# A change to a kernel

A Trainium2 kernel in raw Bass. Each change is traced through the code before it is run; then its result is given, and at the end why.

## The inputs

From the reference program:

~~~python
D_MODEL = 2048
BATCH = 1
SEQ = 256
DEPTH = 1
HEAD_DIM = 64
N_MIX_HEADS = D_MODEL // HEAD_DIM
A_HEADS = 3 * N_MIX_HEADS // 8
B_GROUPS = N_MIX_HEADS // 4
C_HEADS = N_MIX_HEADS - A_HEADS - B_GROUPS
A_WIDTH = A_HEADS * HEAD_DIM
B_WIDTH = B_GROUPS * HEAD_DIM
C_WIDTH = C_HEADS * HEAD_DIM
D_MIX = A_WIDTH + B_WIDTH + C_WIDTH
DILATED_PATTERNS = ((128, 1), (512, 4), (2048, 16))
BLOCK = 128
REL_BUCKETS = 32
REL_MAX_DISTANCE = 2048
CHUNK = 128
W_LORA = 64
A_LORA = 64
G_LORA = 256
C_LORA = W_LORA + A_LORA + G_LORA
C_IN_COLS = 3 * C_WIDTH + C_LORA
RWKV_GN_EPS = 64e-5
MEM_TOKENS = 256
MEM_HEADS = 4
MEM_HEAD_DIM = 128
MEM_INNER = MEM_HEADS * MEM_HEAD_DIM
D_FF = 5632
CONV_WIDTH = 3
IN_COLS = 3 * A_WIDTH + 2 * B_WIDTH + C_IN_COLS
NORM_EPS = 1e-6
NEG_INF = -1e30
DEPTH_2 = 2
GRID_W = 64
CTX_LEN = 256
D_MIX_2 = D_MODEL
D_CONV = D_MIX_2 // 4
D_ATTN = D_MIX_2 // 2
D_POOL = D_MIX_2 // 4
N_HEADS = 8
V_DIM = D_ATTN // N_HEADS
QK_DIM = V_DIM // 2
def setup_inputs(seed=0):
    out = dict(first_inputs(seed))
    for name, value in second_inputs(seed + 1).items():
        if name != "x":
            out[name + "_2"] = value
    return out
def setup_inputs(seed=0):
    import zlib
    import numpy as np
    out = dict(_drawn_inputs(seed))
    spreads = {}
    factors = {'rwkv_a0': 2.91,
     'rwkv_k_k': 38.327,
     'rwkv_ln_bias': 8.0,
     'ffn_conv_b': 6.769,
     'ctx_2': 4.477,
     'c_ctx_2': 2.921,
     'lam_q1_2': 8.0,
     'lam_k1_2': 8.0,
     'lam_q2_2': 64.0,
     'lam_k2_2': 64.0,
     'subln_g_2': 57.28,
     'pool_scale_2': 46.123}
    for name, (base, spread) in spreads.items():
        noise = np.random.default_rng([zlib.crc32(name.encode()), seed]).standard_normal(out[name].shape)
        drawn = base * np.exp(spread * noise) if base else spread * noise
        out[name] = jnp.asarray(drawn.astype(out[name].dtype))
    for name, factor in factors.items():
        out[name] = (out[name] * factor).astype(out[name].dtype)
    return out
~~~

## The kernel

This version passes the check below. Parts that the changes do not touch are left out, as marked.

~~~python
import math
from contextlib import ExitStack
import numpy as np
import concourse.bass as bass
from concourse import mybir
F32 = mybir.dt.float32
F32R = mybir.dt.float32r
ACT = mybir.ActivationFunctionType
ALU = mybir.AluOpType
AX = mybir.AxisListType
P = 128
T = 256
D = 2048
KC = D // P
HEAD = 64
A_TILES, B_TILES, C_TILES = 6, 4, 6
A_HEADS = 12
FF = 5632
FT = FF // P
MEM_HEADS = 4
SLOTS = 4
SLOT = KC * P
DOWN = FT // 4
RMS1_EPS, GN_EPS, RMS2_EPS, LN2_EPS = 1e-6, 64e-5, 1e-5, 1e-5
ALPHA = (2 * 2) ** 0.25
# ... lines 26 to 28 left out
TURN = [piece for m in range(4) for piece in [("mod", 4 * m + k) for k in range(4)] + [("in1", m)]]
# ... lines 30 to 49 stand in the diff
def conv_tile(n):
# ... lines 51 to 55 left out
GATE_TILES = [("a", h) for h in range(8)]
# ... lines 57 to 62 stand in the diff
for _layer in range(2):
    FREED.append([])
    for _j, (_kind, _) in enumerate(BESIDE[_layer]):
# ... lines 66 to 78 left out
for _name, _n in VECS:
# ... lines 80 to 101 left out
    scaled = np.log(np.maximum(dd, 1) / 16) / np.log(2048 / 16)
# ... lines 103 to 124 left out
        lo, hi = np.clip(tok - w // 2, 0, T), np.clip(tok + w - w // 2, 0, T)
# ... lines 126 to 129 left out
def build(nc, d):
    with ExitStack() as ctx:
        def sem(name):
            return ctx.enter_context(nc.semaphore(name))
# ... lines 134 to 137 left out
        class Memory:
            def __init__(self, stack, suffix, dtype):
                self.parts, start = [], 0
                for name, n in AREAS:
                    self.parts.append((start, start + n, stack.enter_context(nc.sbuf_tensor(name + suffix, [P, n], dtype))))
# ... lines 143 to 152 left out
        bk = [ctx.enter_context(nc.psum_tensor(f"bank{i}", [P, 512], F32)) for i in range(8)]
# ... lines 154 to 164 left out
        X_AT = whole.at
# ... lines 166 to 169 left out
        X, H, Y = ([tiles(a[:, s * KC * T:(s + 1) * KC * T]) for s in range(2)] for a in (x_all, h_all, y_all))
        H2 = h_all.rearrange("p (s t n) -> p t s n", s=2, n=T)
        X2 = x_all.rearrange("p (s t n) -> p t s n", s=2, n=T)
        Y2 = y_all.rearrange("p (s t n) -> p t s n", s=2, n=T)
        Z = tiles(z_all)
        HI_AT = whole.at
        whole.take(2 * SLOT)
        w_hi = [arena_r[:, HI_AT + i * SLOT:HI_AT + (i + 1) * SLOT] for i in range(2)]
        w_lo = [arena_r[:, i * SLOT:(i + 1) * SLOT] for i in range(SLOTS)]
        class Split:
            def __init__(self, full, hi, lo):
                def view(mem, start, streams):
                    a = mem[:, start:start + streams * KC * T]
                    return a.rearrange("p (s t n) -> p t s n", s=streams, n=T)
                (f_at, n), (h_at, _), (l_at, _) = full, hi, lo
                self.full, self.hi, self.lo = view(arena, f_at, n), view(arena_r, h_at, n), view(arena_r, l_at, n)
                self.hi_f = self.hi.bitcast(F32)
        kbase = whole.take(2 * P + 8)
        ident, ones, mod_sel = kbase[:, 0:P], kbase[:, P:2 * P], kbase[:, 2 * P:2 * P + 8]
        vecs = whole.take(NV)
        def vec(name):
            o, n = VOFF[name]
            return vecs[:, o:o + n]
        MOD = whole.take(96 * 2).rearrange("p (t s) -> p t s", s=2)
        lam = whole.take(16)
        stat = whole.take(512)
# ... lines 196 to 199 left out
        gemm_done, gemm_free = sem("gemm_done"), sem("gemm_free")
        sq_ready, sum_ready, var_ready, std_ready = (
            sem(n) for n in ("sq_ready", "sum_ready", "var_ready", "std_ready"))
        w_high, w_split, rhs_made, rhs_high, rhs_split = (
            sem(n) for n in ("w_high", "w_split", "rhs_made", "rhs_high", "rhs_split"))
# ... lines 205 to 207 left out
        def S(name):
            if name not in named:
                named[name] = sem(name)
            return named[name]
# ... lines 212 to 234 left out
        def at(view, i):
# ... lines 236 to 238 left out
        X0_AT, X1_AT, H0_AT, H1_AT, Y0_AT, Y1_AT = (X_AT + i * KC * T for i in range(6))
        Z28_AT = Z_AT + 28 * T
# ... lines 241 to 247 stand in the diff
        RHS["out21"].hi_f = RHS["out21"].hi.bitcast(F32)
        a1 = Area(H1_AT, KC * T)
# ... lines 250 to 255 left out
        g_line = h1.take(384)
# ... lines 257 to 299 left out
        ACT_FIRST = (0, 16, 32, FT)
# ... lines 301 to 306 left out
        Z5 = tiles(z_all, 512)
# ... lines 308 to 334 left out
        def _(sp):
            sp.dma_start(kbase, d["k_base"]).then_inc(S("base_loaded"), 16)
            for q in range(4):
                c = slice(q * KC * T // 4, (q + 1) * KC * T // 4)
# ... lines 339 to 345 stand in the diff
                    k = s - SLAB0[name]
                    if 0 <= k < ns:
# ... lines 348 to 353 left out
            def in_turn(kind, n, i):
                src, k = (d["w_in"], i * 4 + (23 + n)) if kind == "in1" else (d["w_mod"], i * 16 + n)
# ... lines 356 to 361 stand in the diff
                sp.dma_start(slot[k % SLOTS], d["w_in"][k, :, :]).then_inc(w_in_slot[k % SLOTS], 16)
            for kind, n in TURN:
                if kind == "in1":
                    sp.wait_ge(gemm_done, 23 + n)
# ... lines 366 to 370 left out
            with sp.Fori(0, 5) as i:
                for kind, n in TURN:
                    if kind == "in1":
                        sp.wait_ge(gemm_done, i * 4 + (23 + 4 + n))
                    else:
                        sp.wait_ge(S("mod_read"), i * 16 + (16 + n - SLOTS + 1))
                    in_turn(kind, n, i + 1)
# ... lines 378 to 384 stand in the diff
                                 src[at, :, :].rearrange("a p n -> p (a n)") if not isinstance(at, int) else src[at, :, :]
                                 ).then_inc(w_in_slot[(s0 + k) % SLOTS], 16)
# ... lines 387 to 392 left out
                full = (ns - SLOTS) // SLOTS
                if full >= 2:
                    with sp.Fori(0, full) as i:
                        for j in range(SLOTS):
                            done, count, per_turn = used(s0 + j)
                            sp.wait_ge(done, i * per_turn + count)
                            load(j, bass.ds(i * SLOTS + (SLOTS + off + j), 1))
                else:
                    full = 0
# ... lines 402 to 408 stand in the diff
        @block.gpsimd
# ... lines 410 to 415 stand in the diff
            load(sgu_w, d["sgu_w"], "sgu_loaded")
# ... lines 417 to 423 stand in the diff
            pool.wait_ge(S("line_stored"), 16)
            pool.wait_ge(gemm_done, TILE0["in1"] + 23)
# ... lines 426 to 455 left out
        def _(pe):
# ... lines 457 to 474 left out
            def colsum4(buf, width, bank):
                if all_sums[0]:
                    pe.wait_ge(S("sum_read"), all_sums[0] - (bank == 6))
                all_sums[0] += 1
                sums[0] += 4
                for k in range(KC):
                    if k % 4 == 0:
                        pe.wait_ge(sq_ready, sums[0] - 3 + k // 4)
                    part_sum(buf, width, bank, k)
                finish_sum(width, bank)
# ... lines 485 to 493 left out
            def part_sum(buf, width, bank, k):
                m = k % 4
# ... lines 496 to 505 stand in the diff
                def tile(j, i):
                    s = s0 + j
                    pe.wait_ge(w_in_slot[s % SLOTS], (i + (s // SLOTS + 1)) * 16)
# ... lines 509 to 550 left out
            def begin(name):
                rhs = RHS[name]
                order = [4 * q + m for q in OUT_ORDER for m in range(4)]
                for part in (order[0:3 * KC // 4], order[3 * KC // 4:]):
                    for j in range(2):
# ... lines 556 to 559 left out
                        for k in part:
# ... lines 561 to 563 left out
                            for m, (w, x) in enumerate(((w_hi[p % 2], rhs.hi), (w_hi[p % 2], rhs.lo), (w_lo[s % SLOTS], rhs.hi))):
                                last = mm(bk[t % 2][:, 0:rhs.hi.shape[2] * T], w[:, c], x[:, k],
# ... lines 566 to 579 stand in the diff
                    if kind == "in1":
                        bank = bk[(23 + n) % 2]
# ... lines 582 to 890 left out
                tiles_summed("out1", group, out1_sq)
            finish_sum(T, 7)
            memory = memory_tiles("kvb")
# ... lines 894 to 1025 left out
            def turned2(layer, t):
# ... lines 1027 to 1034 left out
                else:
# ... lines 1036 to 1038 left out
                        pe.wait_ge(S("v_token"), 8 * layer + t - 17)
# ... lines 1040 to 1045 stand in the diff
                    for comp in range(2):
                        rows = slice(64 * comp, 64 * comp + 64)
# ... lines 1048 to 1095 left out
            for layer in range(2):
                name = f"in2{layer}"
                for t in range(24):
                    if layer == 0:
# ... lines 1100 to 1103 left out
                        else:
                            if t == 12:
# ... lines 1106 to 1136 stand in the diff
                act.wait_ge(w_in_slot[s % SLOTS], (i * turn + (s // SLOTS + 1)) * 16)
                for half in (slice(0, n // 2), slice(n // 2, n)):
                    act.copy(w_hi[p % 2][:, half], slot[s % SLOTS][:, half]).then_inc(w_high, 1)
            def rhs_highs(name, quarters=range(4)):
                r = RHS[name]
                for q in quarters:
                    if name == "out20":
                        act.wait_ge(rhs_made, RHS0[name] + 1)
                    elif name == "out21" and q == OUT_ORDER[3]:
                        act.wait_ge(S("gated"), 16)
                    elif name != "out21":
                        act.wait_ge(rhs_made, RHS0[name] + (OUT1_ORDER.index(q) if name == "out1" else q) + 1)
                    act.copy(r.hi[:, 4 * q:4 * q + 4], r.full[:, 4 * q:4 * q + 4]).then_inc(rhs_high, 1)
# ... lines 1150 to 1181 left out
            def squares_of_x(add_norms):
                for q in range(4):
# ... lines 1184 to 1188 left out
                    f(H[0][:, c], X[0][:, c], ACT.Square).then_inc(sq_ready, 1)
            squares_of_x(0)
            root()
# ... lines 1192 to 1198 stand in the diff
                f(lora[0][0:64, :], Z[0:64, 44, :], ACT.Tanh)
# ... lines 1200 to 1202 left out
            evac("in1", lambda t: at(Z, t + 3) if isinstance(t, int) and t >= 21 else at(Z, t + 26), n=23,
                 between={22: lora_inputs})
# ... lines 1205 to 1459 left out
            for layer in range(2):
                name, w = f"in2{layer}", 512 // (layer + 1)
                ns = 2 - layer
                def z_to(o, width):
                    return lambda t: at(Z5[:, :, 0:width], t + o)
# ... lines 1465 to 1473 left out
                def beside2(j):
# ... lines 1475 to 1497 left out
                    if j == 30:
                        act.wait_ge(S("beside_dve"), 8 * (layer + 1))
# ... lines 1500 to 1507 stand in the diff
                    act.wait_ge(S("down_used"), 3 * 16)
# ... lines 1509 to 1511 left out
                    for q in range(4):
                        c = slice(4 * q, 4 * q + 4)
                        act.wait_ge(x_ready, 8 + q + 1)
                        for k in range(4 * q, 4 * q + 4):
                            last = f(H[0][:, k, :], X[0][:, k, :], ACT.Identity, scale=MOD[:, 16 + k, 0:1], bias=MOD[:, k, 0:1])
                        last.then_inc(rhs_made, 1)
# ... lines 1518 to 1530 stand in the diff
                        act.copy(RHS["in20_late"].hi[:, k:k + 2], RHS["in20"].hi[:, k:k + 2]).then_inc(S("hi_moved"), 1)
# ... lines 1532 to 1536 left out
                for step, (n, sd, h, keys, own) in enumerate(todo):
# ... lines 1538 to 1558 left out
                    f(own.t1, own.t1, ACT.Sqrt).then_inc(S("d_std"), 1)
                    for m in range(layer, PER[layer] - 1):
                        beside2(j + m)
# ... lines 1562 to 1573 stand in the diff
            step = Chain(dve, dve_step)
            counts = {"sum": 0, "std": 0}
            def stt(out, in0, scalar, in1, op0=ALU.mult, op1=ALU.mult):
                return v.scalar_tensor_tensor(out, in0, scalar, in1, op0, op1)
            def tt(out, in0, in1, op=ALU.mult):
                return v.tensor_tensor(out, in0, in1, op)
            def ts(out, in0, s1, s2=None, op0=ALU.mult, op1=ALU.add):
                if s2 is None:
                    return v.tensor_scalar(out, in0, s1, None, op0)
                return v.tensor_scalar(out, in0, s1, s2, op0, op1)
            def wait_sum():
# ... lines 1585 to 1603 stand in the diff
            def normed(dst, src, gain, n):
# ... lines 1605 to 1611 left out
            def low(name, t, i=0, halves=(0, 1)):
                s, p = SLAB0[name] + t, SPLIT0[name] + t
                n, turn = (DOWN * P, 16) if name == "down" else (SLOT, 8)
                for m in halves:
                    half = slice(m * n // 2, (m + 1) * n // 2)
                    dve.wait_ge(w_high, i * turn + (2 * p + m + 1))
                    last = tt(w_lo[s % SLOTS][:, half], slot[s % SLOTS][:, half], w_hi[p % 2].bitcast(F32)[:, half], ALU.subtract)
                if m:
                    last.then_inc(w_split, 1)
            def lows(name, first, n):
                turns(dve, n, lambda j, i: low(name, first + j, i))
            def rhs_low(name, q):
                r, c = RHS[name], slice(4 * q, 4 * q + 4)
                order = OUT_ORDER if name in ("out20", "out21") else OUT1_ORDER if name == "out1" else range(4)
                dve.wait_ge(rhs_high, RHS0[name] + order.index(q) + 1)
                tt(r.lo[:, c], r.full[:, c], r.hi_f[:, c], ALU.subtract).then_inc(rhs_split, 1)
            def rhs_made_and_split(name, make):
                for q in range(4):
                    make(q).then_inc(rhs_made, 1)
                    if q:
                        rhs_low(name, q - 1)
                rhs_low(name, 3)
            def norm_quarter(dst, src, gain):
                return lambda q: normed(dst[:, 4 * q:4 * q + 4], src[:, 4 * q:4 * q + 4], gain[:, 4 * q:4 * q + 4], 4)
            def gains(n):
# ... lines 1637 to 1650 stand in the diff
                init = 0.8 - 0.6 * math.exp(-0.3 * layer)
                step(ts(lam[:, 10 + layer:11 + layer], lam[:, 8 + layer:9 + layer], -1.0, -init))
# ... lines 1653 to 1687 left out
                    dve.sem_inc(S("sum_read"), 1)
# ... lines 1689 to 1731 left out
                    dve.sem_inc(S("sum_read"), 1)
                    step(v.reciprocal(stat[:, 0:T], stat[:, 0:T]))
                    normed(Z[:, 22:26], Z[:, 22:26], vec("gsn"), B_TILES).then_inc(S("g_normed"), 1)
                def gated(half):
                    dve.wait_ge(S("mixed"), half + 1)
                    for c in (2 * half, 2 * half + 1):
                        y = Y[0][:, 6 + c, :]
                        m = bk[6][:, (c % 2) * T:(c % 2 + 1) * T].rearrange("p (t n) -> p t n", n=P)
                        step(tt(y.rearrange("p (t n) -> p t n", n=P), m, spread(sgu_b[:, c, :], 2), ALU.add))
                        last = tt(y, y, Z[:, 18 + c, :])
                    last.then_inc(S("b_gated"), 1)
# ... lines 1743 to 1837 left out
                dve.sem_inc(S("sum_read"), 1)
# ... lines 1839 to 1953 left out
            def modulate(layer, s, quarter=None):
                m = MOD[:, layer * 48:layer * 48 + 48, s]
                for k in range(KC) if quarter is None else range(4 * quarter, 4 * quarter + 4):
                    last = ts(H[s][:, k, :], X[s][:, k, :], m[:, 16 + k:17 + k], m[:, k:k + 1])
                return last
            step(modulate(0, 1))
            dve.sem_inc(S("ctx_modulated"), 1)
# ... lines 1961 to 1966 stand in the diff
                out = f"out2{layer}"
                conv2 = vec("conv2")[:, 12 * layer:12 * layer + 12].rearrange("p (k c) -> p c k", c=4)
                def rope(t):
                    if t == 0:
                        dve.wait_ge(S("rope_loaded"), 16 * (layer + 1))
                    dve.wait_ge(S("rot"), 16 * layer + t + 1)
                    dve.wait_ge(S("roped"), 16 * layer + t) if 16 * layer + t else None
                    z = Z5[:, t, 0:T]
                    tt(rope_t1, z, rope_cos)
                    step(tt(rope_t2, bk[2 + t % 2][:, 0:T], rope_sin))
                    tt(z, rope_t1, rope_t2, ALU.add).then_inc(S("roped"), 1)
# ... lines 1978 to 2019 left out
                if layer == 0:
                    r = RHS[name]
                    for q in range(4):
# ... lines 2023 to 2027 left out
# ... lines 2028 to 2038 stand in the diff
# ... lines 2039 to 2099 left out
                dve.sem_inc(y_ready, 1)
                if layer == 0:
# ... lines 2102 to 2153 stand in the diff
# ... lines 2154 to 2166 left out
    lam = lambda x, y: np.concatenate([np.concatenate([a[x], a[y]]).T, zeros((64, 4), f)])
# ... lines 2168 to 2183 left out
    up = tiled(a["ffn_w_up"][0], KC)[order]
    down = tiled(a["ffn_w_down"][0], FT)
# ... lines 2186 to 2196 left out
        "w_in2": np.concatenate([tiled(w, KC)[o] for w, o in zip(a["w_in_2"], in2_order())]),
        "w_out2": np.concatenate([tiled(w, KC) for w in a["w_out_2"]]),
# ... lines 2199 to 2217 left out
~~~

## The check

Each version is built for the chip and then run in the instruction-level simulator with its race detector on. The run must end, and the outputs must be finite and agree with the reference within bounds. A version can fail by a data race, a semaphore race, a deadlock, NaN or inf, wrong values, a read of memory that it has not written, or a refusal by the build. The simulator fills memory that was never written with NaN and refuses most reads of bytes that still belong to an earlier tile.

## Change 1, to the kernel above

~~~diff
--- before.py
+++ after.py
@@ -30,20 +30,22 @@
 IN1_US, MOD_US = 0.434, 0.87
 BESIDE_TILES, BESIDE_SLABS = 23 + 6 * 4, 23 + 6 * 16
 STAGES = [("in1", BESIDE_TILES, BESIDE_SLABS), ("kva", 4, 4), ("out1", 16, 16), ("kvb", 4, 4), ("q", 4, 4), ("wo", 16, 4),
-          ("up", 88, 88), ("down", 16, 64), ("in20", 56, 56), ("out20", 16, 16), ("in21", 56, 56), ("out21", 16, 16)]
+          ("up", 88, 88), ("down", 16, 64), ("in20", 56, 56),
+          ("out20", 8, 8), ("out20_x", 8, 8), ("out20_ctx", 8, 8), ("in21", 56, 56), ("out21", 16, 16)]
 TILE0, SLAB0 = {}, {}
 _t = _s = 0
 for _name, _nt, _ns in STAGES:
     TILE0[_name], SLAB0[_name] = _t, _s
     _t, _s = _t + _nt, _s + _ns
 TILES = {name: nt for name, nt, _ in STAGES}
-SPLIT = [("in1", 0, 23), ("out1", 0, 16), ("q", 0, 4), ("up", 0, 88), ("down", 0, 64), ("in20", 1, 55), ("out20", 0, 16),
+SPLIT = [("in1", 0, 23), ("out1", 0, 16), ("q", 0, 4), ("up", 0, 88), ("down", 0, 64), ("in20", 1, 55), ("out20", 0, 8),
+         ("out20_x", 0, 8), ("out20_ctx", 0, 8),
          ("in21", 0, 56), ("in21_ctx", 0, 0), ("out21", 0, 16)]
 SPLIT0, RHS0, _n = {}, {}, 0
 for _name, _first, _nt in SPLIT:
     SPLIT0[_name] = _n - _first
     _n += _nt
-for _i, _name in enumerate(n for n, _, _ in SPLIT if n != "down"):
+for _i, _name in enumerate(n for n, _, _ in SPLIT if n not in ("down", "out20_x", "out20_ctx")):
     RHS0[_name] = 4 * _i
 OUT1_ORDER = (3, 2, 0, 1)
 HEAD_LIST = [[(0, h) for h in range(8)] + [(1, h) for h in range(8)], [(0, h) for h in range(8)]]
@@ -57,6 +59,7 @@
 BESIDE = [CONV_TILES + POOL_TILES + GATE_TILES, POOL_TILES + CONV_TILES + GATE_TILES]
 POOL_STEP = [11, 2]
 OUT_ORDER = (0, 3, 1, 2)
+RESIDUAL = [[(1, 2, 3, 4), (1, 2, 5, 6)], [(7, 8, 9, 10)]]
 PER = [2, 4]
 FREED = []
 _act = _dve = 0
@@ -241,7 +244,8 @@
         RHS = {"in1": Split((H0_AT, 1), (Y0_AT, 1), (Z_AT, 1)), "out1": Split((Y0_AT, 1), (H0_AT, 1), (Y0_AT, 1)),
                "q": Split((H0_AT, 1), (Z28_AT, 1), (H0_AT, 1)),
                "up": Split((H0_AT, 1), (Y0_AT, 1), (H0_AT, 1)), "in20": Split((H0_AT, 2), (Y0_AT, 2), (X0_AT, 2)),
-               "in20_late": Split((H0_AT, 2), (H0_AT, 2), (X0_AT, 2)), "out20": Split((Y0_AT, 2), (H0_AT, 2), (Y0_AT, 2)), "in21": Split((H0_AT, 1), (Y0_AT, 1), (H0_AT, 1)),
+               "in20_late": Split((H0_AT, 2), (H0_AT, 2), (X0_AT, 2)), "out20": Split((Y0_AT, 2), (H0_AT, 2), (Y0_AT, 2)),
+               "out20_x": Split((Y0_AT, 1), (H0_AT, 1), (Y0_AT, 1)), "out20_ctx": Split((Y1_AT, 1), (H1_AT, 1), (Y1_AT, 1)), "in21": Split((H0_AT, 1), (Y0_AT, 1), (H0_AT, 1)),
                "in21_ctx": Split((H1_AT, 1), (Y1_AT, 1), (H1_AT, 1)), "in21_both": Split((H0_AT, 2), (Y0_AT, 2), (H0_AT, 2)),
                "out21": Split((Y1_AT, 1), (H0_AT, 1), (Y1_AT, 1))}
         RHS["out21"].hi = arena_r[:, Z_AT:Z_AT + 2 * KC * T].rearrange("p (t a s n) -> p t a s n", a=2, s=1, n=T)[:, :, 1]
@@ -339,7 +343,8 @@
                 sp.dma_start(x_all[:, c], d["xT"][:, c]).then_inc(S(f"x_loaded{q}"), 16)
             sp.dma_start(vecs, d["vecs"]).then_inc(loaded, 16)
             WEIGHTS = {"in1": "w_in", "kva": "w_kv", "out1": "w_out", "kvb": "w_kv", "q": "w_q", "wo": "w_o",
-                       "up": "w_up", "down": "w_down", "in20": "w_in2", "out20": "w_out2", "in21": "w_in2",
+                       "up": "w_up", "down": "w_down", "in20": "w_in2", "out20": "w_out2", "out20_x": "w_out2",
+                       "out20_ctx": "w_out2", "in21": "w_in2",
                        "out21": "w_out2"}
             def used(s):
                 for name, nt, ns in STAGES:
@@ -356,6 +361,7 @@
                 to, done = (slot_in, S("w_in_extra")) if kind == "in1" else (slot[(23 + n) % SLOTS], w_in_slot[(23 + n) % SLOTS])
                 sp.dma_start(to, src[k, :, :] if isinstance(k, int) else
                              src[bass.ds(k, 1), :, :].rearrange("a p n -> p (a n)")).then_inc(done, 16)
+            sp.wait_ge(S("x_loaded3"), 16)
             for k in range(23):
                 if k >= SLOTS:
                     sp.wait_ge(gemm_done, k - SLOTS + 1)
@@ -378,7 +384,7 @@
             sp.wait_ge(S("mem_loaded"), 16)
             for name, nt, ns in STAGES[1:]:
                 src, s0, t0 = d[WEIGHTS[name]], SLAB0[name], TILE0[name]
-                off = ns if name in ("kvb", "in21", "out21") else 0
+                off = ns if name in ("kvb", "out20_x", "out20_ctx", "in21", "out21") else 0
                 size = src.shape[2]
                 def load(k, at):
                     sp.dma_start(slot[(s0 + k) % SLOTS][:, 0:size],
@@ -402,7 +408,10 @@
                 for k in range(SLOTS + SLOTS * full, ns):
                     one(k)
             for q in range(4):
-                sp.wait_ge(S("result"), q + 1)
+                if q < 3:
+                    sp.wait_ge(S("result"), q + 1)
+                else:
+                    sp.wait_ge(S("ln_made"), 13)
                 c = slice(q * KC * T // 4, (q + 1) * KC * T // 4)
                 sp.dma_start(d["out"][:, c], x_all[:, c]).then_inc(S("stored"), 16)
             sp.wait_ge(S("stored"), 64)
@@ -410,6 +419,7 @@
         def _(pool):
             def load(dst, src, name):
                 pool.dma_start(dst, src).then_inc(S(name), 16)
+            pool.wait_ge(S("x_loaded3"), 16)
             load(kmix, d["k_mix"], "mix_loaded")
             load(krw, d["k_rwkv"], "rwkv_loaded")
             load(ups, d["ups"], "rwkv_loaded")
@@ -417,7 +427,7 @@
             for g in range(8):
                 load(sgu_b[64 * (g % 2):64 * (g % 2) + 64, g // 2, :], d["sgu_b"][g:g + 1, :].to_broadcast([64, P]),
                      "sgu_loaded")
-            pool.wait_ge(S("line_ready"), 1)
+            pool.wait_ge(S("lam_line_made"), 2)
             pool.dma_start(d["skew"].rearrange("(h p n) -> h p n", p=P, n=384),
                            g_line[0:A_HEADS, :].rearrange("h (a n) -> h a n", a=1).to_broadcast([A_HEADS, P, 384])
                            ).then_inc(S("line_stored"), 16)
@@ -496,10 +506,10 @@
                 last = mm(bk[bank][32 * m:32 * m + 32, 0:width], ones[:, 0:32], buf[:, k], start=(k < 4), stop=(k >= KC - 4))
                 if k == KC - 1:
                     last.then_inc(S("part_ready"), 1)
-            def finish_sum(width, bank):
+            def finish_sum(width, bank, at=0):
                 parts[0] += 1
                 pe.wait_ge(S("part_copied"), parts[0])
-                mm(bk[bank][:, 0:width], ones, stat[:, 0:width], start=True, stop=True).then_inc(sum_ready, 1)
+                mm(bk[bank][:, 0:width], ones, stat[:, at:at + width], start=True, stop=True).then_inc(sum_ready, 1)
             def gemm(name, rhs, width, chunks=KC, first=0, n=None, opening=None):
                 n = TILES[name] if n is None else n
                 t0, s0 = TILE0[name] + first, SLAB0[name] + first
@@ -566,14 +576,49 @@
                                           start=(k == order[0] and m == 0), stop=(k == order[-1] and m == 2))
                             if k == order[-1]:
                                 last.then_inc(gemm_done, 1)
+            def tile3(name, t, rhs, between={}, opening=None):
+                r = RHS[rhs]
+                n, p, sl = TILE0[name] + t, SPLIT0[name] + t, SLAB0[name] + t
+                pe.wait_ge(w_split, p + 1)
+                pe.wait_ge(gemm_free, n - 1)
+                hi, lo = w_hi[p % 2], w_lo[sl % SLOTS]
+                for k in range(KC):
+                    if k in between:
+                        between[k]()
+                    if opening is not None and k % 4 == 0:
+                        pe.wait_ge(rhs_split, opening + k // 4 + 1)
+                    c = slice(k * P, (k + 1) * P)
+                    mm(bk[n % 2][:, 0:T], hi[:, c], r.hi[:, k], start=(k == 0), stop=False)
+                    mm(bk[n % 2][:, 0:T], hi[:, c], r.lo[:, k], start=False, stop=False)
+                    last = mm(bk[n % 2][:, 0:T], lo[:, c], r.hi[:, k], start=False, stop=(k == KC - 1))
+                last.then_inc(gemm_done, 1)
+            def x_summed(layer, s, group):
+                if group == 0:
+                    pe.wait_ge(S("sum_read"), all_sums[0])
+                    all_sums[0] += 1
+                pe.wait_ge(S("residual"), RESIDUAL[layer][s][group])
+                for k in range(4 * group, 4 * group + 4):
+                    part_sum(X[s], T, 7, k)
+            def squares_summed(s, group):
+                if group == 0:
+                    pe.wait_ge(S("sum_read"), all_sums[0] - 1)
+                    all_sums[0] += 1
+                    sums[0] += 4
+                pe.wait_ge(sq_ready, sums[0] - 3 + group)
+                for k in range(4 * group, 4 * group + 4):
+                    part_sum(H[s], T, 6, k)
+            def ln_between(s):
+                return {0: {6: lambda: x_summed(0, s, 3), 11: lambda: finish_sum(T, 7, s * T)},
+                        2: {0: lambda: (squares_summed(s, 0), squares_summed(s, 1)), 3: lambda: squares_summed(s, 2),
+                            7: lambda: squares_summed(s, 3), 13: lambda: finish_sum(T, 6, s * T)}}
             pe.wait_ge(S("base_loaded"), 16)
             colsum4(H[0], T, 7)
             pe.wait_ge(loaded, 16)
             pe.wait_ge(S("mix_loaded"), 16)
             mm(bk[2][0:A_HEADS, 0:384], vec("table")[0:33, :], kmix[0:33, 0:384], start=True, stop=True
-               ).then_inc(S("line_mm"), 1)
-            pe.wait_ge(S("lam_prod"), 1)
-            mm(bk[3][:, 0:4], ones, lam[:, 0:4], start=True, stop=True).then_inc(S("lam_mm"), 1)
+               ).then_inc(S("line_lam_mm"), 1)
+            pe.wait_ge(S("lam_line_made"), 1)
+            mm(bk[3][:, 0:4], ones, lam[:, 0:4], start=True, stop=True).then_inc(S("line_lam_mm"), 1)
             gemm3("in1", 0, 23)
             def projection1(i):
                 for kind, n in TURN:
@@ -1040,6 +1085,10 @@
                     for c in range(4):
                         last = nc.tensor.transpose(b[:, c * P:(c + 1) * P], Z5[:, t, c * P:(c + 1) * P], ident)
                     last.then_inc(S("v_turned"), 1)
+            def turned_at(layer, t):
+                if layer == 0 or t >= 16:
+                    return [t - 1] if t else []
+                return [m for m in (2 * t - 16, 2 * t - 15) if 0 <= m < t]
             def scores(n, sd, h, keys):
                 o = sd * T
                 for qt in range(2):
@@ -1106,31 +1155,45 @@
                                 pe.wait_ge(S("hi_moved"), 8)
                             gemm3(name, t, 1, rhs=name if t < 12 else "in20_late")
                     elif t < 8:
-                        gemm3(name, t, 1, rhs=None if t == 0 else name)
+                        tile3(name, t, name, ln_between(1).get(t, {}), RHS0[name] if t == 0 else None)
                     else:
                         if t == 8:
                             pe.wait_ge(rhs_split, RHS0["in21_ctx"] + 4)
                         gemm3(name, t, 1, rhs="in21_both")
-                    if t:
-                        turned2(layer, t - 1)
+                    for m in turned_at(layer, t):
+                        turned2(layer, m)
                     if t == 22:
                         scores(*heads_of(layer)[0][0:4])
                 heads(layer)
                 out = f"out2{layer}"
                 begin(out)
-                gemm3(out, 2, 14, rhs=out)
-                w = 512 if layer == 0 else T
-                src = X2 if layer == 0 else X[0]
-                colsum4(src, w, 7)
-                colsum4(H2 if layer == 0 else H[0], w, 6)
+                if layer == 0:
+                    gemm3(out, 2, 6, rhs=out)
+                    groups = {1: {0: lambda: x_summed(0, 0, 0)}, 2: {0: lambda: x_summed(0, 0, 1)}, 6: {8: lambda: x_summed(0, 0, 2)}}
+                    for t in range(8):
+                        tile3("out20_x", t, "out20_x", groups.get(t, {}))
+                    groups = {4: {0: lambda: x_summed(0, 1, 0)}, 5: {0: lambda: x_summed(0, 1, 1)}, 6: {8: lambda: x_summed(0, 1, 2)},
+                              **ln_between(0)}
+                    for t in range(8):
+                        tile3("out20_ctx", t, "out20_ctx", groups.get(t, {}))
+                else:
+                    for t in range(2, 16):
+                        gemm3(out, t, 1, rhs=out)
+                        if t % 4 == 1:
+                            x_summed(1, 0, t // 4 - 1)
+                    x_summed(1, 0, 3)
+                    finish_sum(T, 7)
+                    for q in range(4):
+                        squares_summed(0, q)
+                    finish_sum(T, 6)
         @block.scalar
         def _(act):
             f = nc.scalar.activation
             stds = [0]
-            def root(w=T):
+            def root(w=T, at=0):
                 stds[0] += 1
                 act.wait_ge(var_ready, stds[0])
-                f(stat[:, 0:w], stat[:, 0:w], ACT.Sqrt).then_inc(std_ready, 1)
+                f(stat[:, at:at + w], stat[:, at:at + w], ACT.Sqrt).then_inc(std_ready, 1)
             def high(name, t, i=0):
                 s, p = SLAB0[name] + t, SPLIT0[name] + t
                 n, turn = (DOWN * P, 2) if name == "down" else (SLOT, 1)
@@ -1192,7 +1255,7 @@
             high("in1", 0)
             rhs_highs("in1")
             high("in1", 1)
-            act.wait_ge(S("lam_mm"), 1)
+            act.wait_ge(S("line_lam_mm"), 2)
             f(lam[:, 4:8], bk[3][:, 0:4], ACT.Exp).then_inc(S("lam_exp"), 1)
             def lora_inputs():
                 act.wait_ge(S("lora_mixed"), 1)
@@ -1500,8 +1563,45 @@
                         last.then_inc(gemm_free, 31)
                     else:
                         last.then_inc(S(FREED[layer][j][0]), 1)
+                def gated(s, t, done, columns):
+                    gate = MOD[:, layer * 48 + 32 + t:layer * 48 + 33 + t, s]
+                    return f(Z5[:, t, s * T:(s + 1) * T], bk[done % 2][:, columns:columns + T], ACT.Identity, scale=gate)
+                def squared(s, q):
+                    act.wait_ge(S("centred"), 4 * (s + 2 * layer) + q + 1)
+                    f(H[s][:, 4 * q:4 * q + 4], X[s][:, 4 * q:4 * q + 4], ACT.Square).then_inc(sq_ready, 1)
+                def modulated(s, q):
+                    act.wait_ge(S("ln_made"), 4 * s + q + 1)
+                    for k in range(4 * q, 4 * q + 4):
+                        last = f(H[s][:, k, :], X[s][:, k, :], ACT.Identity, scale=MOD[:, 64 + k, s:s + 1], bias=MOD[:, 48 + k, s:s + 1])
+                    last.then_inc(rhs_made, 1)
+                def modulated_high(s, q):
+                    r = RHS[("in21", "in21_ctx")[s]]
+                    act.wait_ge(rhs_made, RHS0[("in21", "in21_ctx")[s]] + q + 1)
+                    act.copy(r.hi[:, 4 * q:4 * q + 4], r.full[:, 4 * q:4 * q + 4]).then_inc(rhs_high, 1)
+                def normed_beside(s, stage, evacuate):
+                    for t in range(8):
+                        if t == 1:
+                            squared(s, 3)
+                        act.wait_ge(gemm_done, TILE0[stage] + t + 1)
+                        if t == 7 and s == 0:
+                            evacuate(t)
+                            high(stage, t + 2)
+                        else:
+                            high(stage, t + 2)
+                            evacuate(t)
+                        if t == 0:
+                            for q in range(3):
+                                squared(s, q)
+                        if t == 1:
+                            root(T, s * T)
+                        if 0 <= t - 3 < 4:
+                            modulated_high(s, t - 3)
+                        if 0 <= t - 2 < 4:
+                            modulated(s, t - 2)
+                def query_out(t):
+                    act.copy(Z5[:, t, 0:T], bk[(TILE0["in21"] + t) % 2][:, 0:T]).then_inc(gemm_free, 1)
                 if layer:
-                    rhs_highs(name)
+                    normed_beside(1, "in21", query_out)
                 else:
                     r = RHS[name]
                     act.wait_ge(S("ctx_modulated"), 1)
@@ -1518,13 +1618,10 @@
                         act.wait_ge(rhs_made, RHS0[name] + q + 1)
                         act.copy(r.hi[:, c, 0], r.full[:, c, 0]).then_inc(rhs_high, 1)
                     high(name, 1)
-                for t in range(24):
-                    if layer == 1 and 1 <= t <= 4:
-                        rhs_highs("in21_ctx", (t - 1,))
+                for t in range(8 * layer, 24):
                     act.wait_ge(gemm_done, TILE0[name] + t + 1)
                     high(name, t + 2)
-                    width = w if t < 8 else 512
-                    act.copy(Z5[:, t, 0:width], bk[(TILE0[name] + t) % 2][:, 0:width]).then_inc(gemm_free, 1)
+                    act.copy(Z5[:, t, :], bk[(TILE0[name] + t) % 2][:, :]).then_inc(gemm_free, 1)
                     if layer == 0 and 2 <= t < 10:
                         act.wait_ge(rhs_split, RHS0[name] + 4)
                         k = 2 * (t - 2)
@@ -1562,12 +1659,37 @@
                 beside2(31)
                 name = f"out2{layer}"
                 rhs_highs(name, OUT_ORDER if layer == 0 else OUT_ORDER[3:])
-                evac(name, z_to(0, w), width=w, then=(("in21", 0), ("in21", 1)) if layer == 0 else ())
-                for q in range(4):
-                    act.wait_ge(S("centred"), 4 * layer + q + 1)
-                    c = slice(4 * q, 4 * q + 4)
-                    f(H2[:, c, 0:ns], X2[:, c, 0:ns], ACT.Square).then_inc(sq_ready, 1)
-                root(w)
+                if layer == 0:
+                    for t in range(8):
+                        done = TILE0[name] + t
+                        act.wait_ge(gemm_done, done + 1)
+                        high(name, t + 2)
+                        gated(0, t, done, 0)
+                        gated(1, t, done, T).then_inc(gemm_free, 1)
+                    for t in range(8):
+                        done = TILE0["out20_x"] + t
+                        act.wait_ge(gemm_done, done + 1)
+                        if t < 7:
+                            high("out20_x", t + 2)
+                        gated(0, 8 + t, done, 0).then_inc(gemm_free, 1)
+                    high("out20_ctx", 1)
+                    normed_beside(0, "out20_ctx", lambda t: gated(1, 8 + t, TILE0["out20_ctx"] + t, 0).then_inc(gemm_free, 1))
+                else:
+                    for t in range(KC):
+                        done = TILE0[name] + t
+                        act.wait_ge(gemm_done, done + 1)
+                        if t < KC - 2:
+                            high(name, t + 2)
+                        gated(0, t, done, 0).then_inc(gemm_free, 1)
+                    for q in range(4):
+                        squared(0, q)
+                    root()
+                    for q in range(3):
+                        act.wait_ge(S("ln_made"), 8 + q + 1)
+                        for t in range(4 * q, 4 * q + 4):
+                            last = f(X[0][:, t, :], X[0][:, t, :], ACT.Identity, scale=vec("lng")[:, KC + t:KC + t + 1],
+                                     bias=vec("lnb")[:, KC + t:KC + t + 1])
+                        last.then_inc(S("result"), 1)
         @block.vector
         def _(dve):
             v = nc.vector
@@ -1585,19 +1707,19 @@
                 counts["sum"] += 1
                 dve.wait_ge(sum_ready, counts["sum"])
             gathered = [0]
-            def gather(w, bank):
+            def gather(w, bank, at=0, of=1):
                 gathered[0] += 1
                 dve.wait_ge(S("part_ready"), gathered[0])
-                ts(stat[:, 0:w], bk[bank][:, 0:w], 1.0 / 32).then_inc(S("part_copied"), 1)
-            def rstd(n, eps, w=T, bank=7, parts=False):
-                if parts or bank == 6:
+                ts(stat[:, at:at + w], bk[bank][:, 0:w], 1.0 / (32 * of)).then_inc(S("part_copied"), 1)
+            def rstd(n, eps, w=T, bank=7, parts=False, at=0):
+                if parts:
                     gather(w, bank)
                 wait_sum()
-                ts(stat[:, 0:w], bk[bank][:, 0:w], 1.0 / n, eps).then_inc(var_ready, 1)
+                ts(stat[:, at:at + w], bk[bank][:, 0:w], 1.0 / n, eps).then_inc(var_ready, 1)
                 counts["std"] += 1
                 dve.wait_ge(std_ready, counts["std"])
                 dve.sem_inc(S("sum_read"), 1)
-                step(v.reciprocal(stat[:, 0:w], stat[:, 0:w]))
+                step(v.reciprocal(stat[:, at:at + w], stat[:, at:at + w]))
             def spread(ap, times):
                 one = ap.rearrange("p (a n) -> p a n", a=1)
                 return one.to_broadcast([P, times, ap.shape[1]]) if times > 1 else one
@@ -1637,14 +1759,14 @@
                 return vec("g")[:, n * KC:(n + 1) * KC]
             dve.wait_ge(S("base_loaded"), 16)
             dve.wait_ge(loaded, 16)
-            tt(lam[:, 0:4], vec("lamq"), vec("lamk")).then_inc(S("lam_prod"), 1)
+            tt(lam[:, 0:4], vec("lamq"), vec("lamk")).then_inc(S("lam_line_made"), 1)
             rstd(D, RMS1_EPS, parts=True)
             low("in1", 0)
             rhs_made_and_split("in1", norm_quarter(H[0], X[0], gains(0)))
             low("in1", 1)
-            dve.wait_ge(S("lam_prod"), 1)
-            dve.wait_ge(S("line_mm"), 1)
-            v.tensor_copy(g_line[0:A_HEADS, :], bk[2][0:A_HEADS, 0:384]).then_inc(S("line_ready"), 1)
+            dve.wait_ge(S("lam_line_made"), 1)
+            dve.wait_ge(S("line_lam_mm"), 1)
+            v.tensor_copy(g_line[0:A_HEADS, :], bk[2][0:A_HEADS, 0:384]).then_inc(S("lam_line_made"), 1)
             dve.wait_ge(S("lam_exp"), 1)
             step(tt(lam[:, 8:10], lam[:, 4:6], lam[:, 6:8], ALU.subtract))
             for layer in range(2):
@@ -1961,6 +2083,61 @@
             rstd(D, RMS1_EPS)
             for q in range(4):
                 add_quarter(Y[0], gains(5), q)
+            def fold_affine():
+                for s in range(2):
+                    scale, shift, both = MOD[:, 64:80, s], MOD[:, 48:64, s], stat[:, T:T + KC]
+                    step(tt(both, vec("lnb")[:, 0:KC], scale))
+                    step(tt(shift, shift, both, ALU.add))
+                    step(tt(scale, scale, vec("lng")[:, 0:KC]))
+            def residual(s, t, stage, n):
+                dve.wait_ge(gemm_free, TILE0[stage] + n + 1)
+                return stt(X[s][:, t, :], X[s][:, t, :], ALPHA, Z5[:, t, s * T:(s + 1) * T], op1=ALU.add)
+            def ln_centre(layer, s, quarters):
+                mean = spread(bk[7][:, 0:T], 4)
+                for q in quarters:
+                    c = slice(4 * q, 4 * q + 4)
+                    tt(X[s][:, c], X[s][:, c], mean, ALU.subtract).then_inc(S("centred"), 1)
+                if q == 3:
+                    dve.wait_ge(S("centred"), 4 * (s + 2 * layer) + 4)
+                    dve.sem_inc(S("sum_read"), 1)
+            def ln_normed(s, q):
+                c = slice(4 * q, 4 * q + 4)
+                tt(X[s][:, c], X[s][:, c], spread(stat[:, s * T:(s + 1) * T], 4)).then_inc(S("ln_made"), 1)
+            def normed_beside(s, before, stage, after):
+                rhs = ("in21", "in21_ctx")[s]
+                residual(s, 15, before, 7).then_inc(S("residual"), 1)
+                low(stage, 1, halves=(0,))
+                if s == 1:
+                    rhs_low("in21", 3)
+                gather(T, 7, s * T, D)
+                low(stage, 1, halves=(1,))
+                wait_sum()
+                ln_centre(0, s, (0, 1, 2))
+                after(0)
+                low(stage, 2)
+                ln_centre(0, s, (3,))
+                after(1)
+                low(stage, 3, halves=(0,))
+                gather(T, 6, s * T)
+                low(stage, 3, halves=(1,))
+                rstd(D, LN2_EPS, T, 6, at=s * T)
+                ln_normed(s, 0)
+                after(2)
+                low(stage, 4)
+                ln_normed(s, 1)
+                after(3)
+                low(stage, 5)
+                ln_normed(s, 2)
+                ln_normed(s, 3)
+                after(4)
+                low(stage, 6)
+                rhs_low(rhs, 0)
+                after(5)
+                low(stage, 7)
+                rhs_low(rhs, 1)
+                after(6)
+                low(stage, 8)
+                rhs_low(rhs, 2)
             for layer in range(2):
                 ns, w = 2 - layer, 512 // (layer + 1)
                 name = f"in2{layer}"
@@ -2028,11 +2205,19 @@
                         tt(r.lo[:, c, 1], r.full[:, c, 1], r.hi_f[:, c, 1], ALU.subtract).then_inc(rhs_split, 1)
                     low(name, 1)
                 todo = heads_of(layer)
-                for t in range(24):
-                    if layer == 0 or t >= 4:
-                        low(name, t + 2)
-                    if 1 <= t <= 16:
+                for t in range(7 * layer, 24):
+                    low(name, t + 2)
+                    if layer == 0 and 1 <= t <= 16:
                         rope(t - 1)
+                    if layer == 0 and t == 3:
+                        fold_affine()
+                    if layer == 1 and 8 <= t <= 16:
+                        for m in [15] if t == 16 else range(2 * t - 16, min(2 * t - 14, t)):
+                            rope(m)
+                    if layer == 1 and 9 <= t <= 12:
+                        for k in range(4 * t - 36, 4 * t - 32):
+                            last = ts(X[0][:, k, :], X[0][:, k, :], vec("lng")[:, k:k + 1], vec("lnb")[:, k:k + 1])
+                        step(last)
                     if t == 22:
                         maxima(*todo[0])
                         combined(*todo[0])
@@ -2102,52 +2287,44 @@
                     dve.sem_inc(rhs_made, 4)
                 for q in OUT_ORDER[3 * layer:]:
                     rhs_low(out, q)
-                lows(out, 2, 2)
                 if layer == 0:
                     dve.wait_ge(S("x_back"), 32)
-                for t in range(KC):
-                    dve.wait_ge(gemm_free, TILE0[f"out2{layer}"] + t + 1)
-                    for s in range(ns):
-                        z = Z5[:, t, s * T:(s + 1) * T]
-                        gate = MOD[:, layer * 48 + 32 + t:layer * 48 + 33 + t, s]
-                        step(ts(z, z, gate))
-                        last = stt(X[s][:, t, :], X[s][:, t, :], ALPHA, z, op1=ALU.add)
-                    step(last)
-                    if t < KC - 4:
-                        low(out, t + 4)
-                dve.sem_inc(sq_ready, 4)
-                if layer == 0:
-                    lows("in21", 0, 2)
-                gather(w, 7)
-                wait_sum()
-                mean = bk[7][:, 0:w].rearrange("p (s n) -> p s n", n=T)
-                for t in range(KC):
-                    last = stt(X2[:, t, 0:ns], mean, -1.0 / D, X2[:, t, 0:ns], op1=ALU.add)
-                    if t % 4 == 3:
-                        last.then_inc(S("centred"), 1)
-                dve.wait_ge(S("centred"), 4 * layer + 4)
-                dve.sem_inc(S("sum_read"), 1)
-                rstd(D, LN2_EPS, w, bank=6)
-                def scaled(s, q):
-                    for t in range(4 * q, 4 * q + 4):
-                        lg = vec("lng")[:, KC * layer + t:KC * layer + t + 1]
-                        last = stt(X[s][:, t, :], X[s][:, t, :], lg, stat[:, s * T:(s + 1) * T])
-                    step(last)
-                    for t in range(4 * q, 4 * q + 4):
-                        last = ts(X[s][:, t, :], X[s][:, t, :], vec("lnb")[:, KC * layer + t:KC * layer + t + 1], op0=ALU.add)
-                    return last
-                def scaled_and_modulated(s, q):
-                    step(scaled(s, q))
-                    return modulate(1, s, q)
-                if layer == 0:
-                    rhs_made_and_split("in21", lambda q: scaled_and_modulated(0, q))
+                    for t in range(8):
+                        low(out, t + 2)
+                        residual(0, t, out, t)
+                        last = residual(1, t, out, t)
+                        if t % 4 == 3:
+                            last.then_inc(S("residual"), 1)
+                    for t in range(7):
+                        low("out20_x", t + 2)
+                        last = residual(0, 8 + t, "out20_x", t)
+                        if t == 3:
+                            last.then_inc(S("residual"), 1)
+                    def ctx_residual(t):
+                        last = residual(1, 8 + t, "out20_ctx", t)
+                        if t == 3:
+                            last.then_inc(S("residual"), 1)
+                    normed_beside(0, "out20_x", "out20_ctx", ctx_residual)
+                    normed_beside(1, "out20_ctx", "in21", lambda t: None)
+                    rhs_low("in21_ctx", 3)
+                else:
+                    for t in range(KC):
+                        if t < KC - 2:
+                            low(out, t + 2)
+                        last = residual(0, t, out, t)
+                        if t % 4 == 3:
+                            last.then_inc(S("residual"), 1)
+                    gather(T, 7, 0, D)
+                    wait_sum()
+                    ln_centre(1, 0, range(4))
+                    gather(T, 6)
+                    rstd(D, LN2_EPS, T, 6)
                     for q in range(4):
-                        scaled_and_modulated(1, q).then_inc(rhs_made, 1)
-                        low("in21", 2 + q)
-                        rhs_low("in21_ctx", q)
-                else:
-                    for q in range(4):
-                        scaled(0, q).then_inc(S("result"), 1)
+                        ln_normed(0, q)
+                    dve.wait_ge(S("ln_made"), 12)
+                    for t in range(12, KC):
+                        last = ts(X[0][:, t, :], X[0][:, t, :], vec("lng")[:, KC + t:KC + t + 1], vec("lnb")[:, KC + t:KC + t + 1])
+                    last.then_inc(S("ln_made"), 1)
 def tiled(w, chunks):
     k, n = w.shape
     return np.ascontiguousarray(w.reshape(chunks, P, n // P, P).transpose(2, 1, 0, 3).reshape(n // P, P, chunks * P))
~~~

### Trace

1. The diff, hunk by hunk.
 - `STAGES`/`SPLIT`: `out20` becomes 8 tiles plus `out20_x` 8 and `out20_ctx` 8. `RHS0` skips the two new names. `RESIDUAL` is added.
 - `RHS` gains one-stream views over Y0/H0 and Y1/H1.
 - SP: new `WEIGHTS` rows and `off`, waits on `x_loaded3`, and the last store on `ln_made` 13.
 - Pool: a wait on `x_loaded3`, and `lam_line_made` 2.
 - PE: `finish_sum(at)`, `tile3`, `x_summed`, `squares_summed`, `ln_between` (banks 6, 7), `line_lam_mm`, `turned_at`, new out2 loops.
 - ACT: `root(at)`, `gated`, `squared`, `modulated`, `modulated_high`, `normed_beside`, `query_out`, the final affine.
 - DVE: `gather(at, of)`, `rstd(at)`, `fold_affine`, `residual`, `ln_centre`, `ln_normed`, `normed_beside`, rope spread over t=8..16, X affine at t=9..12.

2. Merged semaphores. DVE raises `lam_line_made` to 1 with the lam product, waits for 1, and raises it to 2 with the `g_line` copy. PE waits 1, Pool waits 2. PE raises `line_lam_mm` to 1 (line) then 2 (lam); DVE waits 1, ACT waits 2. The Trainium skill's TensorE page states that matmuls complete in program order, so value 1 means the line product. Closed.

3. Do tile and split counts stay aligned? `out20_x` slab 0 is `out20` slab 8, and `out20_ctx` slab 8 is `in21` slab 0, in both `SLAB0` and `SPLIT0`. DVE lows: `low(out, t + 2)` covers 2..9, `low("out20_x", t + 2)` for t=0..6 covers x 2..8, that is, up to ctx 0. `normed_beside(0)` covers ctx 1..8, and `normed_beside(1)` covers in21 1..8. The layer-1 loop from t=7 starts at 9. No gap and no repeat. ACT highs: ctx 0 at x t=6, ctx 1 explicitly, ctx 2..9 inside `normed_beside`, then in21 2..9, then 10 at t=8. Aligned. `off` = 8 loads w_out2 rows 8..15 for both new stages.

4. `residual` counts. DVE: out20 t=3 gives 1, t=7 gives 2; x t=3 gives 3; x tile 15 gives 4; ctx t=3 gives 5; ctx tile 15 gives 6; layer 1 gives 7..10. `RESIDUAL` lists (1,2,3,4), (1,2,5,6), (7,8,9,10). They agree.

5. Buffers. `squared(0, q)` writes H[0], the hi part of `out20_x`. It follows `centred`, which follows the tile-15 residual, which waits for `gemm_free` of x tile 7. `out20_ctx` reads H1 and Y1 only, so the in21 hi part in Y0 does not collide. `query_out` writes Z5[:, t, 0:T] after in21 tile t; tile 0's matmuls from k=12 wait for `rhs_low("in21", 3)`, which DVE issues after the last residual read. Closed.

6. First pass of the norm beside `out20_ctx` (layer 0, s=0). PE tile 0 at k=6 sums group 3, then `finish_sum` at k=11. DVE centres quarters 0..2, raising `centred` to 1..3. ACT has evacuated tile 0 and waits in `squared(0, q)` for `4 * (s + 2 * layer) + q + 1` = 1, 2, 3. DVE then centres quarter 3 (4), and ACT waits 4 at t=1. ACT increments `sq_ready` four times; PE tile 2 at k=0,3,7 sums bank 6; DVE gathers; PE at k=13 finishes; DVE raises `var_ready`; ACT roots. `ln_made` 1..4 releases `modulated(0, q)`. This pass runs through.

7. `fold_affine`. shift += lnb*scale and scale *= lng on MOD[:, 48:64] and MOD[:, 64:80], with a `step` on each. `modulated` reads exactly MOD 64+k and 48+k. X[0] gets its own lng/lnb at layer-1 t=9..12. The algebra equals the removed `scaled_and_modulated`. Closed.

8. Second pass, s=1 beside `in21`. Which value of `layer` does each engine use? On DVE, `normed_beside(1, "out20_ctx", "in21", ...)` is called in the layer-0 branch and calls `ln_centre(0, s, ...)`; it raises `centred` from 4 to 5, 6, 7, then 8, with its own wait at `4 * (1 + 0) + 4` = 8. On ACT the call is `if layer: normed_beside(1, "in21", query_out)`, so it runs in the loop trip with `layer` = 1. `squared` takes no layer argument: it reads the loop's `layer` when called. For s=1 its wait is 4*(1+2*1)+q+1 = 13 for q=0.

9. Can `centred` reach 13 by another path? The printed increments are all in `ln_centre`: four for s=0, four for s=1, and four from `ln_centre(1, 0, range(4))` in layer 1's out21. The total over the run is 12, and the old increment in the DVE out2 block is deleted. The final `squared(0, q)` asks for 4*2+q+1 = 9..12, consistent with that total. So 13 is never met, and at this moment the count stands at most at 8.

10. Who stops with ACT? ACT halts at t=0 of `normed_beside(1)`, after in21 tile 0 and `high("in21", 2)`. No `sq_ready` for s=1 comes. PE at in21 tile 2, k=0, waits in `squares_summed(1, 0)` for `sq_ready`, if it gets there. DVE passes `ln_centre` quarter 3, then `low("in21", 3, halves=(0,))` needs `w_high` from ACT, which only issues `high("in21", 3)` at t=1. DVE halts there. No engine left running can move `centred`. SP halts once its slots fill.

11. Remaining places. `turned_at(1, t)` gives 0,1 at t=8, up to 14 at t=15 and 15 at t=16, matching DVE's rope ranges. `ln_made` 9..12 then 13 matches the stores. PSUM banks 6 and 7 are guarded by `sum_read`. Nothing there fails earlier.

12. Weighing. Buffers, tile counts and the layer-0 pass hold. The wait for `centred` 13 in ACT's second pass cannot be met on any schedule, because only 12 increments exist, and both DVE and PE then depend on ACT. The forecast is a hang early in the layer-1 input projection.

Verdict before the run: it deadlocks (chance of passing: 3 in 100).

### Result

The version deadlocked.

~~~text
DeadlockException: Deadlock detected!
simulate(): machine quiescent with 48 timeline(s) still parked — deadlock:
  core 0 I-10681: parked on SemWait { wait: SyncWait { sync_type: semaphore, id: 107, ant_name: Some("sq_ready"), wait_mode: sem_ge_imm, wait_value: Some(21), wait_reg: None }, receive_overhead_ns: 29 }
  core 0 I-16706: parked on SemWait { wait: SyncWait { sync_type: semaphore, id: 254, ant_name: Some("centred"), wait_mode: sem_ge_imm, wait_value: Some(13), wait_reg: None }, receive_overhead_ns: 8 }
[cut]
~~~

## Trying a fix

Steps 8 to 10 found it: `centred` 13 is ACT's `squared(1, 0)` with `layer` = 1, a count that never comes. The `sq_ready` 21 wait is PE's, likely `squares_summed(1, 0)`. The repair must give 5..8 here and keep 9..12 in out21; other lines are cut.

~~~diff
--- before.py
+++ after.py
@@ -1568,5 +1568,5 @@
                     return f(Z5[:, t, s * T:(s + 1) * T], bk[done % 2][:, columns:columns + T], ACT.Identity, scale=gate)
                 def squared(s, q):
-                    act.wait_ge(S("centred"), 4 * (s + 2 * layer) + q + 1)
+                    act.wait_ge(S("centred"), 4 * (s if s else 2 * layer) + q + 1)
                     f(H[s][:, 4 * q:4 * q + 4], X[s][:, 4 * q:4 * q + 4], ACT.Square).then_inc(sq_ready, 1)
                 def modulated(s, q):
~~~

The waits become 1..4 for x, 5..8 for the context pass and 9..12 for out21, matching the twelve increments of `ln_centre` in order. ACT then squares, roots and modulates beside in21 as it did beside out20_ctx. The remaining risk lies in layer 1, which has not run yet: a race in left-out buffers, the spread `rope` and `turned_at` calls, or a second hang. The counts printed there agree, so passing is likelier than not. Chance of passing: 77 in 100.

The patched version passed the check.

The pass confirms the new count: the patch cures the fault, adds no order and gives up no part of the change. It was not run on a chip. Passing the base count from each call of `squared` would do as well. The forecast says layer 1 "has not run yet"; in fact ACT's stuck wait follows its wait for in21 tile 0, so that layer had begun. That `sq_ready` belongs to `squares_summed(1, 0)` remained a likely reading.

## Why change 1 failed

The deciding rule is in the code: no increment brings the semaphore to the awaited value. Before the change, ACT's waits for `4 * layer + q + 1` and DVE's four increments per layer stood in the same layer's trip and in layer 0 covered both streams at once, so the loop variable gave both sides one count. On a chip, not run, the same wait would hang; the Trainium skill's page on debugging hangs lists unsatisfiable semaphore waits as a cause.

The trace in hindsight. The forecast was right, by the real cause; steps 8 and 9 decided it, and they hold. Step 10 left open whether PE reaches the sum of squares ("if it gets there"); the parked `sq_ready` wait most likely settles that it did. DVE's stop in the same step is not shown, because the message is cut. Step 9 counted printed lines only. That the patched version passes fits steps 3 to 7 and 11, for the simulator.

To carry over. When a helper inside a layer loop computes its wait from the loop variable, and one engine runs the work a trip later than the engine that posts the increments, compute the awaited number for each call and compare it with the count that the matching increments reach.
